# A change to a kernel

A Trainium2 kernel in raw Bass. Each change is traced through the code before it is run; then its result is given, and at the end why.

## The inputs

From the reference program:

~~~python
D_MODEL = 1024
BATCH = 1
SEQ = 1024
DEPTH = 1
DEC_BATCH = 1
DEC_SEQ = 32
PAST_LEN = 512
CHUNK = 64
D_MIX = D_MODEL
D_CONV = D_MIX // 2
CONV_W = 3
N_HEADS = 8
HEAD_DIM = (D_MIX - D_CONV) // N_HEADS
N_KV_HEADS = 2
GROUP = N_HEADS // N_KV_HEADS
IDX_HEADS = 8
IDX_DIM = 64
TOPK_MAX = 256
Q_BLOCK = 128
N_MEM = 256
MEM_HEADS = 4
MEM_HEAD_DIM = D_MODEL // MEM_HEADS
D_FF = 2816
ALPHA = (2.0 * DEPTH) ** 0.25
BETA = (8.0 * DEPTH) ** -0.25
LN_EPS = 1e-5
MIX_SPLITS = (D_CONV, D_CONV, D_CONV, N_HEADS * HEAD_DIM, N_KV_HEADS * HEAD_DIM,
              N_KV_HEADS * HEAD_DIM, IDX_HEADS * IDX_DIM, IDX_DIM, IDX_HEADS)
D_MIX_IN = sum(MIX_SPLITS)
kernel_name = "hybrid_conv_dsa_streaming_step"
_drawn_inputs = setup_inputs
def setup_inputs(seed: int = 0) -> dict:
    key = jax.random.key(seed)
    ks = iter(jax.random.split(key, 40))
    f32 = jnp.float32
    def nrm(shape, scale=1.0):
        return jax.random.normal(next(ks), shape, f32) * scale
    def gain():
        return 1.0 + nrm((DEPTH, D_MODEL), 0.05)
    def bias():
        return nrm((DEPTH, D_MODEL), 0.02)
    return {
        "x_prompt": nrm((BATCH, SEQ, D_MODEL)),
        "x_sample": nrm((DEC_BATCH, DEC_SEQ, D_MODEL)),
        "cache_conv": nrm((DEPTH, DEC_BATCH, CONV_W - 1, D_CONV)),
        "cache_k": nrm((DEPTH, DEC_BATCH, PAST_LEN, N_KV_HEADS, HEAD_DIM)),
        "cache_v": nrm((DEPTH, DEC_BATCH, PAST_LEN, N_KV_HEADS, HEAD_DIM)),
        "cache_idx_k": nrm((DEPTH, DEC_BATCH, PAST_LEN, IDX_DIM)),
        "cache_mem_k": nrm((DEPTH, DEC_BATCH, N_MEM, MEM_HEADS, MEM_HEAD_DIM)),
        "cache_mem_v": nrm((DEPTH, DEC_BATCH, N_MEM, MEM_HEADS, MEM_HEAD_DIM)),
        "mem_prompt": nrm((BATCH, N_MEM, D_MODEL)),
        "ffn1_gate": nrm((DEPTH, D_MODEL, D_FF), D_MODEL ** -0.5),
        "ffn1_up": nrm((DEPTH, D_MODEL, D_FF), D_MODEL ** -0.5),
        "ffn1_down": nrm((DEPTH, D_FF, D_MODEL), BETA * D_FF ** -0.5),
        "ln1_g": gain(), "ln1_b": bias(),
        "w_mix_in": nrm((DEPTH, D_MODEL, D_MIX_IN), D_MODEL ** -0.5),
        "conv_w": nrm((DEPTH, CONV_W, D_CONV), CONV_W ** -0.5),
        "w_mix_out": nrm((DEPTH, D_MIX, D_MODEL), BETA * D_MIX ** -0.5),
        "ln2_g": gain(), "ln2_b": bias(),
        "w_mem_q": nrm((DEPTH, D_MODEL, MEM_HEADS * MEM_HEAD_DIM), D_MODEL ** -0.5),
        "w_mem_k": nrm((DEPTH, D_MODEL, MEM_HEADS * MEM_HEAD_DIM), D_MODEL ** -0.5),
        "w_mem_v": nrm((DEPTH, D_MODEL, MEM_HEADS * MEM_HEAD_DIM), D_MODEL ** -0.5),
        "w_mem_o": nrm((DEPTH, MEM_HEADS * MEM_HEAD_DIM, D_MODEL), BETA * D_MODEL ** -0.5),
        "ln3_g": gain(), "ln3_b": bias(),
        "ffn2_gate": nrm((DEPTH, D_MODEL, D_FF), D_MODEL ** -0.5),
        "ffn2_up": nrm((DEPTH, D_MODEL, D_FF), D_MODEL ** -0.5),
        "ffn2_down": nrm((DEPTH, D_FF, D_MODEL), BETA * D_FF ** -0.5),
        "ln4_g": gain(), "ln4_b": bias(),
    }
def setup_inputs(seed=0):
    import zlib
    import numpy as np
    out = dict(_drawn_inputs(seed))
    spreads = {}
    factors = {'ln2_b': 2.865, 'ln3_b': 2.827, 'ln4_b': 2.93}
    for name, (base, spread) in spreads.items():
        noise = np.random.default_rng([zlib.crc32(name.encode()), seed]).standard_normal(out[name].shape)
        drawn = base * np.exp(spread * noise) if base else spread * noise
        out[name] = __import__('jax').numpy.asarray(drawn.astype(out[name].dtype))
    for name, factor in factors.items():
        out[name] = (out[name] * factor).astype(out[name].dtype)
    return out
~~~

## The kernel

This version passes the check below. Parts that the changes do not touch are left out, as marked.

~~~python
from contextlib import ExitStack
import concourse.bass as bass
from concourse import mybir
F32 = mybir.dt.float32
F32R = mybir.dt.float32r
ALU = mybir.AluOpType
ACT = mybir.ActivationFunctionType
AX_X = mybir.AxisListType.X
P = 128
D = 1024
KD = D // P
F = 2816
SEQ = 1024
DEC = 32
PAST = 512
HALF = SEQ // 2
SKEYS = PAST + DEC
# ... lines 18 to 20 left out
N_MEM = 256
DCONV = 512
KC = DCONV // P
GC = HALF + DEC
# ... lines 25 to 31 left out
CUT = -2.5e38
FAR = -1.0e30
# ... lines 34 to 40 left out
        self.index = index
        self.sample = index == 1
# ... lines 43 to 45 left out
        self.half_tiles = [[0, 1], [2, 3] + ([4] if self.sample else [])]
    def stat_cols(self, h):
        return [min(self.tiles[t][0], self.cols - P) for t in self.half_tiles[h]]
GROUPS = [Group(0), Group(1)]
def score_tiles(g):
    if not g.sample:
        return [(2, 128, 384, 32), (3, 128, 512, 32)]
    return [(t, 128, 128 * (5 + t), 32) for t in range(4)] + [(4, DEC, SKEYS, (SKEYS // 4) // 8)]
def att_tiles(g):
    return [(t, col, rows, SKEYS if rows == DEC else 128 * (4 * g.index + t + 1))
            for t, (col, rows) in enumerate(g.tiles)]
def key_chunks(keys):
    n = (keys + 511) // 512
    return [(k * (keys // n), keys // n) for k in range(n)]
def idx_jobs(g):
# ... lines 61 to 68 stand in the diff
_at = 0
for _g in GROUPS:
    for _t, _r, _n, _k in score_tiles(_g):
        SCORE_AT[(_g.index, _t)] = _at
        _at += _n
SCORE_COLS = _at
# ... lines 75 to 92 left out
        self.p, self.tile, self.name, self.j, self.g, self.half = p, tile, name, j, g, half
        self.nk, self.rows = nk, rows
        self.slot = p % 2
        self.turn = p // 2
        self.col, self.w = (0, g.cols if g else N_MEM) if half is None else g.halves[half]
# ... lines 98 to 116 left out
    def add(self, tile, name, j, g, half, nk, rows=P):
# ... lines 118 to 168 left out
def norm_strands(made, following, norm, alpha):
    last = [pr for pr in made if pr.half == 1][-4:]
    for h, four in ((0, last), (1, [pr for pr in following if pr.half == 0][:4])):
        def at(i, where, *steps):
# ... lines 173 to 188 left out
    for (h, q), at in starts.items():
# ... lines 190 to 193 left out
    for half in (0, 1):
# ... lines 195 to 197 left out
def make_plan():
# ... lines 199 to 202 left out
    def front(g, norm):
# ... lines 204 to 234 left out
        jobs = idx_jobs(g)
# ... lines 236 to 281 left out
        pr.last = pr.tile in seen
# ... lines 283 to 288 left out
MS_AT, MO_AT = {}, {}
# ... lines 290 to 297 left out
ATT_AT = {0: 0, 1: len(att_jobs(GROUPS[0]))}
# ... lines 299 to 307 left out
def encoder_step(nc, ins, outs):
    ctx = ExitStack()
    with ctx:
        at = [(nc.sbuf_base + 31) // 32 * 32]
        def region(size):
            start = at[0]
            at[0] += (size + 31) // 32 * 32
            return start
        def place(name, shape, dtype, offset):
            return nc.alloc_sbuf_tensor_at(name, shape, dtype, offset=offset)
# ... lines 318 to 324 left out
        HH = place("HH", [P, KD, GC], F32R, r_hh)
        HL = place("HL", [P, KD, GC], F32R, r_hl)
# ... lines 327 to 329 left out
        YCL = place("YCL", [P, KC, GC], F32R, r_hl + KC * GC * 4)
        QIS = place("QIS", [P, HEADS, GC], F32R, r_y)
        QA0 = place("QA0", [P, KC, GC], F32, r_hh)
        PT = place("PT", [P, 8, 4, P], F32, r_xl)
        QM = place("QM", [P, KD, GC], F32, r_hh)
# ... lines 335 to 337 left out
        r_kpa = region(SEQ * 4)
        KPA = place("KPA", [P, SEQ], F32, r_kpa)
        MH = place("MH", [P, KD, N_MEM], F32R, r_kpa)
# ... lines 341 to 350 stand in the diff
        KIP = place("KIP", [P, SEQ], F32, r_kip)
        CK = place("CK", [P, 4, 192], F32, r_kip)
        KIS = place("KIS", [P, SKEYS], F32, region(SKEYS * 4))
        r_sc = region(SCORE_COLS * 4)
        SC = place("SC", [P, SCORE_COLS], F32, r_sc)
        QA1 = place("QA1", [P, KC, GC], F32, r_kip)
        assert r_kip + KC * GC * 4 <= r_sc + 4 * SCORE_AT[1, 0]
        MVT = place("MVT", [P, KD, N_MEM], F32, r_sc)
        CMKT = place("CMKT", [P, KD, N_MEM], F32, r_sc + 8192)
        MKTS = place("MKTS", [P, KD, N_MEM], F32, r_sc)
# ... lines 361 to 367 left out
        KVT = place("KVT", [P, 3, GC], F32, r_a)
        PTM = place("PTM", [P, 2, 2, 288], F32, r_a)
        PM = place("PM", [P, 2, 2, N_MEM], F32, r_a + 4608)
        KIC = place("KIC", [P, 2, SEQ], F32R, r_a)
        RB = place("RB", [P, 2, 512], F32, r_hh + KC * GC * 4)
        KISC = place("KISC", [P, 2, SKEYS], F32R, r_hh + KC * GC * 4 + 4096)
# ... lines 374 to 397 left out
        MSQ = place("MSQ", [P, 3], F32, region(32))
        VAR = place("VAR", [P, 3], F32, region(32))
# ... lines 400 to 406 stand in the diff
        TAILP = place("TAILP", [P, KC, 2], F32, region(32))
        TAILS = place("TAILS", [P, KC, 2], F32, region(32))
# ... lines 409 to 424 left out
        TR = ctx.enter_context(nc.psum_tensor("TR", [P, 2, 1024], F32))
        spill_q = [nc.dram_tensor(f"spill_q{i}", [P, KC, GC], F32, kind="Internal").ap() for i in range(2)]
# ... lines 427 to 430 left out
        def sem(name):
            return ctx.enter_context(nc.semaphore(name))
        def sems(name, n=2):
            return [sem(f"{name}{i}") for i in range(n)]
        raw_loaded = sems("raw_loaded")
        hi_split = sem("hi_split")
        lo_split = sem("lo_split")
        product = sem("product")
        product_read = sems("product_read")
        pe_end, act_end, dve_end, pool_end = sem("pe_end"), sem("act_end"), sem("dve_end"), sem("pool_end")
        consts, masks = sem("consts"), sem("masks")
# ... lines 442 to 448 stand in the diff
        xt_stored = sems("xt_stored")
        yt_loaded = sems("yt_loaded")
        yout_stored = sems("yout_stored")
        tails_stored = sem("tails_stored")
        back_done, back_hi, back_lo = sem("back_done"), sem("back_hi"), sem("back_lo")
        first_hi, first_lo = sem("first_hi"), sem("first_lo")
        late_scaled, late_ready = sem("late_scaled"), sem("late_ready")
        residual = sem("residual")
        fwd_done, fwd_read = sem("fwd_done"), sem("fwd_read")
# ... lines 458 to 475 left out
        var_ready, rstd_ready, xt_ready = sem("var_ready"), sem("rstd_ready"), sem("xt_ready")
        multiplied, hidden_hi, hidden_lo = sem("multiplied"), sem("hidden_hi"), sem("hidden_lo")
        added = sem("added")
        dve_step = sem("dve_step")
        tok_done, tok_read = sem("tok_done"), sem("tok_read")
        tok_stored = sems("tok_stored")
        yc_hi, yc_lo = sem("yc_hi"), sem("yc_lo")
        keys_hi, keys_lo = sem("keys_hi"), sem("keys_lo")
        query_hi, query_lo = sem("query_hi"), sem("query_lo")
        idx_done, relu_done, idx_added = sem("idx_done"), sem("relu_done"), sem("idx_added")
        s_done, nm_ready, exp_done, p_ready = sem("s_done"), sem("nm_ready"), sem("exp_done"), sem("p_ready")
        pt_done, pt_read = sem("pt_done"), sem("pt_read")
        o_done, o_hi, o_lo = sem("o_done"), sem("o_hi"), sem("o_lo")
        ms_done, ms_top, ms_exp, mp_ready = sem("ms_done"), sem("ms_top"), sem("ms_exp"), sem("mp_ready")
        mt_done, mt_read = sem("mt_done"), sem("mt_read")
        mo_done, mo_hi = sem("mo_done"), sem("mo_hi")
        mo_lo = sems("mo_lo")
        gb_loaded, ck_loaded, mem_loaded = sem("gb_loaded"), sem("ck_loaded"), sem("mem_loaded")
# ... lines 494 to 497 left out
        def in_psum(pr):
            start = pr.parts[0][0]
            return LIN[0:pr.rows, pr.slot, start:start + pr.w]
        def cols(pr):
            return slice(pr.col, pr.col + pr.w)
        def spread(h, w):
            return TR[:, 0, 512 * h:512 * h + w]
        def pieces_before(g, a):
            earlier = sum(len(p) for p in turn_pieces(GROUPS[0])) if g.sample else 0
# ... lines 507 to 512 stand in the diff
            return 2 if g.sample else 3
        def weights_of(g, a):
            return PR1[1 - a % 8 // 4][:, a % 4, :] if g.sample else PR0[:, a % 8, :]
        def turn_bank(c):
            return (TR[:, 0, 0:512], TR[:, 0, 512:1024], TR[:, 1, 512:1024])[c % 3]
        def bank(k):
            return TR[:, (k % 4) // 2, 512 * (k % 2):512 * (k % 2) + 512]
        def mean_of(h, w):
            return TR[:, 1, 512 * h:512 * h + w]
# ... lines 522 to 559 left out
        def _(pe):
# ... lines 561 to 565 left out
            def linear(prs):
                for pr in prs:
                    if pr.first:
                        pe.wait_ge(lo_split, pr.tile + 1)
                    if pr.turn:
                        pe.wait_ge(product_read[pr.slot], pr.turn)
                lead = prs[0]
# ... lines 573 to 578 left out
                if opens and lead.half == 1:
                    pe.wait_ge(back_lo, LOAD_AT[lead.g.index] + len(lead.g.tiles))
                for c in range(lead.nk):
                    if opens and lead.half == 0 and c % 4 == 0:
                        if c:
                            pe.wait_ge(back_lo, LOAD_AT[lead.g.index] + 2)
                        else:
                            pe.wait_ge(first_lo, 2 * lead.g.index + 2)
                    if c == 4:
                        middle(lead)
                    if c == 6 and len(prs) == 2:
                        middle(prs[1])
                    if lead.name == "mixout" and lead.j == 0:
                        if c == 0:
                            pe.wait_ge(conv_lo_back, 16 * lead.g.index + 16)
# ... lines 594 to 600 stand in the diff
                        low_wait(pe, lead.half, lead.after_norm, c)
                    if lead.name == "memo" and lead.j == 0:
                        if lead.g.sample and lead.half:
                            pe.wait_ge(mo_lo[1], 8 + 5 * (c // 4 + 1))
                        else:
                            pe.wait_ge(mo_lo[lead.half], 8 * lead.g.index + c + 1)
                    for pr in prs:
                        for wt, x in ((WH, hi), (WH, lo), (WL, hi)):
                            for out, col, w in pr.parts:
                                last = pe.matmul(LIN[0:pr.rows, pr.slot, out:out + w], wt[:, pr.tile % RING, c, 0:pr.rows],
# ... lines 611 to 619 left out
            def middle(pr):
                if pr.norm is not None and pr.j == 1:
                    if pr.norm == 0:
                        pe.wait_ge(pt_read, 7)
# ... lines 624 to 648 left out
            def memory_step(g, h, q, step):
                parts = memory_parts(g, h)
                s0, o0 = MS_AT[g.index, h, q], MO_AT[g.index, h, q]
# ... lines 652 to 673 left out
                def values(o):
                    pe.wait_ge(mt_read, s0 + len(parts))
                    k = 4 * (4 * g.index + MEMORY_UNITS.index((h, q))) + o - 2
                    if k >= 0:
                        before = MEMORY_UNITS[k // 4 % 4]
                        pe.wait_ge(mo_lo[before[0]], lows_after(GROUPS[k // 16], *before, k % 4))
                    for mb in range(2):
                        last = pe.matmul(LIN[:, o % 2, 512:768], MV[:, mb, (4 * q + o) * P:(4 * q + o + 1) * P],
                                         PTM[:, mb, o // 2, 0:256], start=(mb == 0), stop=(mb == 1))
                    last.then_inc(mo_done, 1)
# ... lines 684 to 739 left out
            def index_job(g, a):
                t, rows, k0, w, h = idx_jobs(g)[a]
                k = IDX_AT[g.index] + a
                kmat = KISC if rows == DEC else KIC
# ... lines 744 to 818 left out
            for s, (name, g, products) in enumerate(PLAN.segments):
# ... lines 820 to 836 left out
                elif name == "att":
                    s0, o0 = ATT_AT[g.index], ATT_AT[g.index] // 4
                    jobs = att_jobs(g)
                    def scores(p):
                        t, col, rows, keys, kvg, hh = jobs[2 * p]
                        if 2 * p >= ahead(g):
                            pe.wait_ge(nm_ready, s0 + 2 * p + 2 - ahead(g))
                        if not g.sample:
                            pe.wait_ge(queries_loaded, 16)
                        else:
                            pe.wait_ge(next_queries, 16)
# ... lines 848 to 864 stand in the diff
                        for i, (k0, n) in enumerate(turn_pieces(g)[a]):
                            c = pieces_before(g, a) + i
                            pe.wait_ge(pt_read, 7 + max(c - 2, 0))
                            for kb in range(0, n, P):
                                w = min(P, n - kb)
                                last = pe.transpose(turn_bank(c)[0:w, kb:kb + rows],
                                                    weights_of(g, a)[0:rows, k0 + kb:k0 + kb + w], ident[0:rows, 0:rows])
                            last.then_inc(pt_done, 1)
                    def values(q):
                        t, col, rows, keys, kvg, _ = jobs[4 * q]
# ... lines 875 to 888 stand in the diff
                    for p in range(early_pairs(g)):
                        scores(p)
                    for n in range(len(jobs) // 2):
# ... lines 892 to 894 left out
                        if n + early_pairs(g) < len(jobs) // 2:
                            scores(n + early_pairs(g))
                        if n % 2 == 0 and n:
                            values(n // 2 - 1)
# ... lines 899 to 905 stand in the diff
        def _(act):
            moves = [0]
# ... lines 908 to 912 left out
            def move(dst, src):
                act.dma_start(dst, src).then_inc(moved, 16)
                moves[0] += 16
            def all_moved():
                act.wait_ge(moved, moves[0])
            def split_hi(n, after=None):
# ... lines 919 to 924 left out
                act.activation(WH[:, n % RING, 0:nk, 0:width], WRAW[:, n % 2, 0:nk, 0:width], ACT.Copy).then_inc(hi_split, 1)
# ... lines 926 to 928 left out
            def from_feature(b, col, rows, hi):
                act.wait_ge(back_done, b + 1)
                src = TR[:, b % 2, :].rearrange("p (d t) -> p d t", d=KD)[:, :, 0:rows]
                act.activation(hi[:, :, col:col + rows], src, ACT.Copy).then_inc(back_hi, 1)
            def from_feature_part(b, col, part):
# ... lines 934 to 936 left out
                act.activation(XH[:, 4 * part:4 * part + 4, col:col + P], src, ACT.Copy).then_inc((first_hi, back_hi)[part], 1)
# ... lines 938 to 984 left out
            def memory_step(g, h, q, step):
                parts = memory_parts(g, h)
                s0, o0 = MS_AT[g.index, h, q], MO_AT[g.index, h, q]
# ... lines 988 to 1005 left out
                def out_hi(o):
                    act.wait_ge(mo_done, o0 + o + 1)
                    c0 = g.halves[h][0]
                    act.activation(HH[:, 4 * q + o, c0:c0 + 256], LIN[:, o % 2, 512:768], ACT.Copy).then_inc(mo_hi, 1)
# ... lines 1010 to 1026 left out
                if step == 6 and len(parts) == 3:
                    act.wait_ge(mo_done, o0 + 5)
                    act.activation(HH[:, 4 * q:4 * q + 4, HALF:HALF + DEC],
                                   TR[:, 0, 512:512 + 4 * DEC].rearrange("p (o t) -> p o t", o=4), ACT.Copy).then_inc(mo_hi, 1)
            def tokens(g, t):
# ... lines 1032 to 1039 left out
                act.activation(WI[0:rows, t, :], bank(k)[0:rows, 320:328], ACT.Copy, scale=WI_SCALE).then_inc(tok_read, 1)
# ... lines 1041 to 1054 left out
            def key_rows(g, kind, b):
                c0 = g.index * HALF
                j = 0 if kind == "index" else 1
                pr = [pr for pr in PLAN.products if pr.name == "mix" and pr.g is g and pr.j == j and pr.half == 1][0]
                act.wait_ge(product_read[pr.slot], pr.turn + 1)
                if kind == "index":
                    move(KIP[b:b + 64, c0:c0 + HALF], KVT[0:64, 0, 0:HALF])
                    if g.sample:
# ... lines 1063 to 1070 stand in the diff
                        move(KSA[:, PAST:SKEYS], KVT[:, 1, HALF:])
            def spill_residual(g, h):
                c0, w = g.halves[h]
                act.wait_ge(x_hi[h], KD * (g.index + 1))
                act.dma_start(spill_y[g.index][:, :, c0:c0 + w], Y[:, :, c0:c0 + w]).then_inc(y_spilled, 16)
            def spill_queries(g):
                for pr in [pr for pr in PLAN.products if pr.name == "mix" and pr.g is g and pr.kind == "q"]:
                    act.wait_ge(product_read[pr.slot], pr.turn + 1)
                act.dma_start(spill_q[g.index][:, :, 0:g.cols], QX[:, 0:KC, 0:g.cols]).then_inc(queries_spilled, 16)
# ... lines 1080 to 1093 left out
            def index_job(g, a):
                t, rows, k0, w, h = idx_jobs(g)[a]
# ... lines 1096 to 1103 left out
            def memory_turn(k):
                act.wait_ge(pt_done, k + 1)
                act.activation((MKTOK if k < 2 else MV)[:, k % 2, :], TR[:, k % 2, :], ACT.Copy).then_inc(pt_read, 1)
                if k % 2:
                    act.wait_ge(pt_read, k + 1)
# ... lines 1109 to 1114 left out
            def cached_memory(k):
                act.wait_ge(pt_done, k + 5)
                act.activation(CMKT[:, 4 * k:4 * k + 4, :].rearrange("p a b -> p (a b)"), TR[:, k, :], ACT.Copy)\
                    .then_inc(pt_read, 1)
                if k == 1:
                    act.wait_ge(pt_read, 6)
                    move(mem_keys[:, :, :], CMKT[:, :, :])
            def cached_keys():
                act.wait_ge(pt_done, 7)
# ... lines 1124 to 1131 stand in the diff
                if kind == "norm":
                    norm_step(*what)
                elif kind == "memory":
# ... lines 1135 to 1143 left out
                elif kind == "index keys":
                    all_moved()
                    keys = HALF * (current[0].index + 1)
                    act.activation(KIC[:, 0, 0:keys], KIP[:, 0:keys], ACT.Copy).then_inc(keys_hi, 1)
                elif kind == "sample keys":
                    act.wait_ge(query_lo, 2 * HEADS)
                    act.activation(KISC[:, 0, :], KIS[:, :], ACT.Copy).then_inc(keys_hi, 1)
# ... lines 1151 to 1156 left out
                elif kind == "first queries":
                    act.wait_ge(queries_spilled, 32)
                    act.dma_start(QA0[:, :, 0:HALF], spill_q[0][:, :, 0:HALF]).then_inc(queries_loaded, 16)
# ... lines 1160 to 1273 left out
            for s, (name, g, products) in enumerate(PLAN.segments):
# ... lines 1275 to 1330 left out
                elif name == "att":
                    s0, o0 = ATT_AT[g.index], ATT_AT[g.index] // 4
                    jobs = att_jobs(g)
                    def exponent(a):
                        t, col, rows, keys, kvg, hh = jobs[a]
                        q = a % 8
                        act.wait_ge(nm_ready, s0 + a + 1)
                        pr = weights_of(g, a)[0:rows, 0:keys]
                        act.activation(pr, pr, ACT.Exp, bias=NMA[0:rows, q:q + 1], scale=-1.0,
                                       accum_out=RSA[0:rows, q:q + 1]).then_inc(exp_done, 1)
                    def out_hi(q):
                        t, col, rows, keys, kvg, _ = jobs[4 * q]
# ... lines 1343 to 1353 stand in the diff
                            depth = min(n, P)
                            blocks = slice(k0 // P, (k0 + n + P - 1) // P)
                            src = turn_bank(c).rearrange("p (k q) -> p k q", q=P)[0:depth, 0:(n + P - 1) // P, 0:rows]
                            act.activation(PT[0:depth, blocks, slot, 0:rows], src, ACT.Copy).then_inc(pt_read, 1)
# ... lines 1358 to 1361 left out
                    for a in range(len(jobs)):
                        if a + more < len(jobs):
                            exponent(a + more)
# ... lines 1365 to 1371 stand in the diff
        @block.vector
        def _(dve):
            steps = [0]
# ... lines 1375 to 1390 left out
            def low_part_of(b, col, part):
# ... lines 1392 to 1394 left out
                dve.tensor_tensor(lo, src, hi.bitcast(F32), ALU.subtract).then_inc((first_lo, back_lo)[part], 1)
            def first_of(b):
                return b + 1 if b < MEM_AT else b - LOAD_AT[1] + 3
            def first_lows(n):
                while lows[0] < min(n, NT):
# ... lines 1400 to 1402 left out
                    dve.tensor_tensor(WL[:, k % RING, 0:nk, 0:width], WRAW[:, k % 2, 0:nk, 0:width],
                                      WH[:, k % RING, 0:nk, 0:width].bitcast(F32), ALU.subtract).then_inc(lo_split, 1)
                    lows[0] += 1
            lows = [0]
            def index_query(g, h):
                lo, c0 = 64 * (h % 2), g.tiles[score_tiles(g)[0][0]][0]
                dve.wait_ge(query_hi, HEADS * g.index + h + 1)
                dve.tensor_tensor(QIS[64 - lo:128 - lo, h, c0:g.cols], QX[lo:lo + 64, 4 + h // 2, c0:g.cols],
                                  QIS[lo:lo + 64, h, c0:g.cols].bitcast(F32), ALU.subtract).then_inc(query_lo, 1)
            def index_job(g, a):
                t, rows, k0, w, h = idx_jobs(g)[a]
                k = IDX_AT[g.index] + a
                sc = SC[0:rows, SCORE_AT[(g.index, t)] + k0:SCORE_AT[(g.index, t)] + k0 + w]
# ... lines 1416 to 1428 left out
            def select(g):
                tiles = score_tiles(g)
                for k in range(0, len(tiles), 2):
                    pair = tiles[k:k + 2]
                    keys_of = [SC[0:rows, SCORE_AT[(g.index, t)]:SCORE_AT[(g.index, t)] + keys] for t, rows, keys, _ in pair]
                    with dve.Fori(0, pair[0][3]):
                        for i, sc in enumerate(keys_of):
                            dve.max(M8[0:pair[i][1], i, :], sc)
                        dve.drain()
                        for i, sc in enumerate(keys_of):
# ... lines 1439 to 1445 stand in the diff
                dve.wait_ge(fwd_done, k + 1)
                for h in range(2):
# ... lines 1448 to 1455 left out
                dve.scalar_tensor_tensor(buf[0:rows, q, :], src, MVAR[0:rows, q, 0:1], GB[0:rows, 0, :],
                                         ALU.subtract, ALU.mult).then_inc(fwd_read, 1)
# ... lines 1458 to 1461 left out
                dve.scalar_tensor_tensor(buf[0:rows, q, :], buf[0:rows, q, :], RSTD[0:rows, q:q + 1], GB[0:rows, 1, :],
                                         ALU.mult, ALU.add).then_inc(xt_ready, 1)
# ... lines 1464 to 1536 left out
            def memory_step(g, h, q, step):
                parts = memory_parts(g, h)
                s0, o0 = MS_AT[g.index, h, q], MO_AT[g.index, h, q]
# ... lines 1540 to 1554 left out
                def out_lo(o):
                    c0 = g.halves[h][0]
                    dve.wait_ge(mo_hi, o0 + o + 1)
                    dve.tensor_tensor(HL[:, 4 * q + o, c0:c0 + 256], LIN[:, o % 2, 512:768],
                                      HH[:, 4 * q + o, c0:c0 + 256].bitcast(F32), ALU.subtract).then_inc(mo_lo[h], 1)
# ... lines 1560 to 1668 left out
            for s, (name, g, products) in enumerate(PLAN.segments):
# ... lines 1670 to 1692 left out
                elif name == "att":
                    s0, o0 = ATT_AT[g.index], ATT_AT[g.index] // 4
                    jobs = att_jobs(g)
                    def peak(a):
                        t, col, rows, keys, kvg, hh = jobs[a]
                        q = a % 8
                        if (g.index, t) in SCORE_AT:
                            at_ = SCORE_AT[(g.index, t)]
                            mask = SC[0:rows, at_:at_ + keys]
# ... lines 1702 to 1707 stand in the diff
                                dve.wait_ge(tok_stored[i], 48 * ((k + 1 - i) // 2))
                        if g.sample and a == 4:
                            dve.wait_ge(added, ADDED_AT[2, 1])
                        if a >= 8:
                            dve.wait_ge(pt_done, 7 + pieces_before(g, a - 7))
                        dve.tensor_tensor_reduce(
                            weights_of(g, a)[0:rows, 0:keys], score_place(g, a)[0:rows, 0:keys], mask,
                            -ATT_SCALE, 3.0e38, ALU.add, ALU.min, NMA[0:rows, q:q + 1]).then_inc(nm_ready, 1)
                    def out_lo(q):
                        t, col, rows, keys, kvg, _ = jobs[4 * q]
# ... lines 1718 to 1723 stand in the diff
                    def shares(p):
                        _, _, rows, keys, _, _ = jobs[2 * p]
                        q = 2 * p % 8
                        dve.wait_ge(exp_done, s0 + 2 * p + 2)
                        link(dve.reciprocal(RRA[0:rows, q:q + 2], RSA[0:rows, q:q + 2]))
                        for a in (2 * p, 2 * p + 1):
                            pr = weights_of(g, a)[0:rows, 0:keys]
                            dve.tensor_scalar(pr, pr, RRA[0:rows, a % 8:a % 8 + 1], None, ALU.mult).then_inc(p_ready, 1)
                    pairs, early = len(jobs) // 2, early_pairs(g)
# ... lines 1733 to 1738 left out
                    for n in range(pairs):
                        if n + early < pairs:
                            peak(2 * (n + early))
                            peak(2 * (n + early) + 1)
                        if n + 1 < pairs:
# ... lines 1744 to 1750 stand in the diff
        def _(pool):
            def begin(s):
                if barriers(s) and s not in JOINED:
# ... lines 1754 to 1756 left out
            def split_lo(n):
# ... lines 1758 to 1761 left out
                pool.tensor_tensor(WL[:, n % RING, 0:nk, 0:width], WRAW[:, n % 2, 0:nk, 0:width],
                                   WH[:, n % RING, 0:nk, 0:width].bitcast(F32), ALU.subtract).then_inc(lo_split, 1)
            pool.memset(ident[:, :], 0.0).then_inc(consts, 1)
            pool.memset(DM[:, :], 0.0).then_inc(consts, 1)
# ... lines 1766 to 1768 left out
            pool.memset(DM[0:CHUNK, 256 - CHUNK:256], FAR).then_inc(masks, 1)
# ... lines 1770 to 1776 left out
            def move(dst, src):
                pool.dma_start(dst, src).then_inc(spilled, 16)
                moves[0] += 16
# ... lines 1780 to 1823 left out
            def consume_ffn(pr):
                if pr.kind == "up":
                    pool.wait_ge(product_read[pr.slot], pr.turn + 1)
                    pool.tensor_tensor(FP_[:, cols(pr)], FG[:, 0, cols(pr)], FG[:, 1, cols(pr)], ALU.mult).then_inc(multiplied, 1)
# ... lines 1828 to 1830 left out
                    pool.tensor_tensor(HL[:, pr.f, cols(pr)], FP_[:, cols(pr)], HH[:, pr.f, cols(pr)].bitcast(F32),
                                       ALU.subtract).then_inc(hidden_lo, 1)
                    pool.wait_ge(hidden_lo, pr.event)
                elif pr.kind == "down" and pr.half is None:
# ... lines 1835 to 1837 left out
                    pool.wait_ge(product_read[pr.slot], pr.turn + 1)
# ... lines 1839 to 1841 left out
            for s, (name, g, products) in enumerate(PLAN.segments):
                begin(s)
                current[0] = g
                if name == "att":
                    if not g.sample:
                        pool.wait_ge(idx_done, IDX_AT[1] + len(idx_jobs(GROUPS[1])))
                        pool.wait_ge(y_spilled, 64)
                        pool.dma_start(Y[:, :, 0:HALF], spill_y[0][:, :, 0:HALF]).then_inc(residual_back, 16)
                        pool.wait_ge(rest_spilled, 32 * SPILLS)
                        pool.dma_start(HL[:, 0:KC, 0:HALF].bitcast(F32), spill_cl[0][:, :, 0:HALF]).then_inc(conv_lo_back, 16)
                        for t, (col, rows) in enumerate(g.tiles):
                            pool.wait_ge(s_done, 8 * t + 8)
# ... lines 1854 to 1859 stand in the diff
                        pool.dma_start(Y[:, :, :], spill_y[1][:, :, :]).then_inc(residual_back, 16)
                        pool.dma_start(HL[:, 0:KC, :].bitcast(F32), spill_cl[1][:, :, :]).then_inc(conv_lo_back, 16)
                        pool.dma_start(HH[:, 0:KC, :].bitcast(F32), spill_ch[1][:, :, :]).then_inc(conv_hi_back[0], 16)
                elif name == "chain":
# ... lines 1864 to 1870 stand in the diff
                        for pr in prs:
                            if pr.norm is not None:
                                statistics(pr)
# ... lines 1874 to 1908 left out
~~~

## The check

Each version is built for the chip and then run in the instruction-level simulator with its race detector on. The run must end, and the outputs must be finite and agree with the reference within bounds. A version can fail by a data race, a semaphore race, a deadlock, NaN or inf, wrong values, a read of memory that it has not written, or a refusal by the build. The simulator fills memory that was never written with NaN and refuses most reads of bytes that still belong to an earlier tile. The race detector takes semaphore waits and drains, with what follows from them, as order. Queue order serves between TensorE's matmuls and transposes, except in the row-tile case below; on another engine it does not order a compute instruction's write after an earlier compute instruction's read, whatever the distance. It also counts as data races, when nothing orders them, two engines on one PSUM bank and 32-partition quadrant, reads included; two matmuls from different row tiles of one tiling mode into one bank and quadrant; and two Pool instructions in which different Q7 cores both read or both write the same 16 partitions, the cores being counted from each operand's start partition. A wait on an engine's compute instruction covers its earlier compute instructions. Most reads of SBUF or PSUM bytes last written under another tensor's name are refused, padding included.

## Change 1, to the kernel above

~~~diff
--- before.py
+++ after.py
@@ -61,8 +61,9 @@
     chunks = [(t, rows, k0, w) for t, rows, keys, _ in score_tiles(g) for k0, w in key_chunks(keys)]
     return [(*chunk, h) for c in range(0, len(chunks), 2) for h in range(HEADS) for chunk in chunks[c:c + 2]]
 def att_jobs(g):
-    return [(t, col, rows, keys, kvg, hh) for t, col, rows, keys in att_tiles(g)
+    jobs = [(t, col, rows, keys, kvg, hh) for t, col, rows, keys in att_tiles(g) if rows == P
             for kvg in range(2) for hh in range(4)]
+    return jobs + [(4, HALF, 4 * DEC, SKEYS, kvg, None) for kvg in range(2)] if g.sample else jobs
 def turn_pieces(g):
     return [[(k0, min(512, keys - k0)) for k0 in range(0, keys, 512)] for _, _, _, keys, _, _ in att_jobs(g)]
 SCORE_AT = {}
@@ -341,10 +342,9 @@
         ML = place("ML", [P, KD, N_MEM], F32R, r_kpa + KD * N_MEM * 4)
         KPB = place("KPB", [P, SEQ], F32, region(SEQ * 4))
         KSA = place("KSA", [P, SKEYS], F32, region(SKEYS * 4))
-        KSB = place("KSB", [P, SKEYS], F32, region(SKEYS * 4))
         VP = place("VP", [P, 8, P], F32, region(SEQ * 4))
+        VS = place("VS", [P, 5, P], F32, region(5 * P * 4))
         assert at[0] >= r_kpa + 2 * KD * N_MEM * 4
-        VS = place("VS", [P, 5, P], F32, region(5 * P * 4))
         MKT = place("MKT", [P, KD, N_MEM], F32, region(KD * N_MEM * 4))
         MV = place("MV", [P, 2, D], F32, region(2 * D * 4))
         r_kip = region(SEQ * 4)
@@ -400,7 +400,9 @@
         INV = place("INV", [P, 3], F32, region(32))
         GCOL = place("GCOL", [P, 3, KD], F32, region(96))
         BCOL = place("BCOL", [P, 3, KD], F32, region(96))
-        DM = place("DM", [P, 256], F32, region(1024))
+        r_dm = region(1024)
+        DM = place("DM", [P, 256], F32, r_dm)
+        QS = place("QS", [P, 4 * DEC], F32, r_dm)
         WI = place("WI", [P, 5, 8], F32, region(160))
         CW = place("CW", [P, 3, KC], F32, region(64))
         CPREV = place("CPREV", [P, KC, 2], F32, region(32))
@@ -442,7 +444,8 @@
         moved, spilled = sem("moved"), sem("spilled")
         y_spilled, rest_spilled = sem("y_spilled"), sem("rest_spilled")
         queries_spilled, queries_loaded = sem("queries_spilled"), sem("queries_loaded")
-        next_queries = sem("next_queries")
+        next_queries, sample_queries = sem("next_queries"), sem("sample_queries")
+        selected, mask_spread = sem("selected"), sem("mask_spread")
         residual_back, conv_lo_back = sem("residual_back"), sem("conv_lo_back")
         conv_hi_back = sems("conv_hi_back", 4)
         xt_loaded = sems("xt_loaded", 4)
@@ -507,6 +510,8 @@
             return earlier + sum(len(p) for p in turn_pieces(g)[:a])
         def ahead(g):
             return 2 if g.sample else 4
+        def outputs(g):
+            return 9 if g.sample else 8
         def score_place(g, a):
             return LIN[:, a % 2, :] if g.sample else LIN[:, (a % 4) // 2, 512 * (a % 2):512 * (a % 2) + 512]
         def early_pairs(g):
@@ -594,7 +599,7 @@
                             for t in [0] if lead.g.sample else lead.g.half_tiles[lead.half]:
                                 pe.wait_ge(conv_hi_back[t], 16 * lead.g.index + 16)
                         if c == KC:
-                            pe.wait_ge(o_lo, ATT_AT[lead.g.index] // 4 + 2 * (lead.g.half_tiles[lead.half][-1] + 1))
+                            pe.wait_ge(o_lo, ATT_AT[lead.g.index] // 4 + (4, 8 + lead.g.index)[lead.half])
                     if lead.kind == "down" and lead.j == 0:
                         pe.wait_ge(hidden_lo, PLAN.hidden_done[lead.which, lead.g.index, lead.part, c, lead.half])
                     if lead.after_norm is not None and lead.pair:
@@ -848,17 +853,42 @@
                         if p == 0:
                             for pr in PLAN.segments[s - 1][2][-2:]:
                                 pe.wait_ge(product_read[pr.slot], pr.turn + 1)
+                        if t == 4:
+                            sample_scores(p)
+                            return
                         for k0 in range(0, keys, 512):
                             w = min(512, keys - k0)
                             for odd in range(2):
                                 h, lo = 4 * kvg + hh + odd, 64 * odd
                                 same = (kvg == 0) == (lo == 0)
-                                kmat = (KSA if same else KSB) if rows == DEC else (KPA if same else KPB)
+                                kmat = KPA if same else KPB
                                 mm = pe.matmul(score_place(g, 2 * p + odd)[0:rows, k0:k0 + w],
                                                (QA1 if g.sample else QA0)[lo:lo + 64, h // 2, col:col + rows],
                                                kmat[lo:lo + 64, k0:k0 + w], start=True, stop=True)
                                 if k0 + w == keys:
                                     mm.then_inc(s_done, 1)
+                    def sample_scores(p):
+                        pe.wait_ge(sample_queries, 64)
+                        for k0 in range(0, SKEYS, 512):
+                            w = min(512, SKEYS - k0)
+                            for kvg in range(2):
+                                mm = pe.matmul(score_place(g, 2 * p + kvg)[:, k0:k0 + w], QS[64 * kvg:64 * kvg + 64, :],
+                                               KSA[64 * kvg:64 * kvg + 64, k0:k0 + w], start=True, stop=True)
+                                if k0 + w == SKEYS:
+                                    mm.then_inc(s_done, 1)
+                    def sample_values():
+                        pe.wait_ge(pt_read, 7 + pieces_before(g, len(jobs)))
+                        pe.wait_ge(o_lo, o0 + 8)
+                        nb = (SKEYS + P - 1) // P
+                        for kvg in range(2):
+                            for kb in range(nb):
+                                w = min(P, SKEYS - kb * P)
+                                for odd in range(2):
+                                    last = pe.matmul(TR[64 * odd:64 * odd + 64, 1, 64 * kvg:64 * kvg + 64],
+                                                     VS[0:w, kb, 64 * kvg:64 * kvg + 64],
+                                                     PT[0:w, kb, kvg, 64 * odd:64 * odd + 64],
+                                                     start=(kb == 0), stop=(kb == nb - 1))
+                        last.then_inc(o_done, 1)
                     def turn(a):
                         t, col, rows, keys, kvg, hh = jobs[a]
                         pe.wait_ge(p_ready, s0 + a + 1)
@@ -875,14 +905,13 @@
                         pe.wait_ge(pt_read, 7 + pieces_before(g, 4 * q + 4))
                         if q:
                             pe.wait_ge(o_lo, o0 + q)
-                        vmat = VS if rows == DEC else VP
                         nb = (keys + P - 1) // P
                         for kb in range(nb):
                             w = min(P, keys - kb * P)
                             for odd in range(2):
                                 last = pe.matmul(TR[64 * odd:64 * odd + 64, 1, 0:2 * rows]
                                                  .rearrange("p (a b) -> p a b", a=2),
-                                                 vmat[0:w, kb, 64 * kvg:64 * kvg + 64],
+                                                 VP[0:w, kb, 64 * kvg:64 * kvg + 64],
                                                  PT[0:w, kb, 2 * odd:2 * odd + 2, 0:rows],
                                                  start=(kb == 0), stop=(kb == nb - 1))
                         last.then_inc(o_done, 1)
@@ -899,7 +928,10 @@
                         if n:
                             turn(2 * n)
                             turn(2 * n + 1)
-                    values(len(jobs) // 4 - 1)
+                    if g.sample:
+                        sample_values()
+                    else:
+                        values(len(jobs) // 4 - 1)
                 if s + 1 not in JOINED:
                     pe.drain().then_inc(pe_end, 1)
         @block.scalar
@@ -1063,8 +1095,6 @@
                         move(KIS[b:b + 64, PAST:SKEYS], KVT[0:64, 0, HALF:])
                 else:
                     move(KPB[b:b + 64, c0:c0 + HALF], KVT[64 - b:128 - b, 1, 0:HALF])
-                    if g.sample:
-                        move(KSB[b:b + 64, PAST:SKEYS], KVT[64 - b:128 - b, 1, HALF:])
                     if b == 0:
                         move(KPA[:, c0:c0 + HALF], KVT[:, 1, 0:HALF])
                     elif g.sample:
@@ -1124,8 +1154,6 @@
                 act.activation(KSA[:, 0:PAST], TR[:, 0, 0:PAST], ACT.Copy)
                 act.activation(KIS[0:64, 0:PAST], TR[0:64, 1, 0:PAST], ACT.Copy).then_inc(pt_read, 1)
                 act.wait_ge(pt_read, 7)
-                move(KSB[0:64, 0:PAST], KSA[64:128, 0:PAST])
-                move(KSB[64:128, 0:PAST], KSA[0:64, 0:PAST])
                 move(KIS[64:128, 0:PAST], KIS[0:64, 0:PAST])
             def take_up(strand):
                 kind, *what = strand
@@ -1343,11 +1371,15 @@
                         act.wait_ge(o_done, o0 + q + 1)
                         if o0 + q == 0:
                             act.wait_ge(idx_added, IDX_AT[1] + len(idx_jobs(GROUPS[1])))
+                        if q == 8:
+                            o = TR[:, 1, 0:4 * DEC].rearrange("p (a b) -> p a b", a=4)
+                            act.activation(HH[:, 4:8, HALF:GC], o, ACT.Copy).then_inc(o_hi, 1)
+                            return
                         o = TR[:, 1, 0:2 * rows].rearrange("p (a b) -> p a b", a=2)
                         act.activation(HH[:, 4 + 2 * kvg:6 + 2 * kvg, col:col + rows], o, ACT.Copy).then_inc(o_hi, 1)
                     def turned(a):
                         t, col, rows, keys, kvg, hh = jobs[a]
-                        slot = (0, 2, 1, 3)[hh]
+                        slot = kvg if t == 4 else (0, 2, 1, 3)[hh]
                         for i, (k0, n) in enumerate(turn_pieces(g)[a]):
                             c = pieces_before(g, a) + i
                             act.wait_ge(pt_done, 7 + c + 1)
@@ -1365,7 +1397,7 @@
                         if a % 4 == 0 and a:
                             out_hi(a // 4 - 1)
                         turned(a)
-                    out_hi(len(jobs) // 4 - 1)
+                    out_hi(outputs(g) - 1)
                     all_moved()
                 if s + 1 not in JOINED:
                     act.drain().then_inc(act_end, 1)
@@ -1439,7 +1471,9 @@
                             dve.match_replace(sc, M8[0:pair[i][1], i, :], sc, TAKEN)
                         dve.drain()
                     for sc in keys_of:
-                        dve.tensor_scalar(sc, sc, CUT, FAR, ALU.is_gt, ALU.mult)
+                        last = dve.tensor_scalar(sc, sc, CUT, FAR, ALU.is_gt, ALU.mult)
+                if g.sample:
+                    last.then_inc(selected, 1)
             def last_norm(k, t, rows, buf, stored):
                 q = t % 2
                 src = TR[0:rows, q, :]
@@ -1702,6 +1736,8 @@
                         else:
                             mask = DM[:, 256 - keys:256]
                         dve.wait_ge(s_done, s0 + a + 1)
+                        if t == 4:
+                            dve.wait_ge(mask_spread, 48)
                         if s0 + a == 4:
                             k = TOK_AT[1] + len(GROUPS[1].tiles)
                             for i in range(2):
@@ -1718,6 +1754,11 @@
                         dve.wait_ge(o_hi, o0 + q + 1)
                         if o0 + q == 0:
                             dve.wait_ge(rest_spilled, 32 * SPILLS)
+                        if q == 8:
+                            o = TR[:, 1, 0:4 * DEC].rearrange("p (a b) -> p a b", a=4)
+                            dve.tensor_tensor(HL[:, 4:8, HALF:GC], o, HH[:, 4:8, HALF:GC].bitcast(F32), ALU.subtract)\
+                                .then_inc(o_lo, 1)
+                            return
                         o = TR[:, 1, 0:2 * rows].rearrange("p (a b) -> p a b", a=2)
                         dve.tensor_tensor(HL[:, 4 + 2 * kvg:6 + 2 * kvg, col:col + rows], o,
                                           HH[:, 4 + 2 * kvg:6 + 2 * kvg, col:col + rows].bitcast(F32), ALU.subtract)                            .then_inc(o_lo, 1)
@@ -1744,7 +1785,7 @@
                             shares(n + 1)
                         if n % 2 == 0 and n:
                             out_lo(n // 2 - 1)
-                    out_lo(len(jobs) // 4 - 1)
+                    out_lo(outputs(g) - 1)
                 if s + 1 not in JOINED:
                     dve.drain().then_inc(dve_end, 1)
         @block.gpsimd
@@ -1854,6 +1895,11 @@
                             pool.dma_start(HH[:, 0:KC, col:col + rows].bitcast(F32), spill_ch[0][:, :, col:col + rows])\
                                 .then_inc(conv_hi_back[t], 16)
                     else:
+                        pool.wait_ge(selected, 1)
+                        at_ = SCORE_AT[1, 4]
+                        for k in range(1, 4):
+                            pool.dma_start(SC[DEC * k:DEC * k + DEC, at_:at_ + SKEYS], SC[0:DEC, at_:at_ + SKEYS])\
+                                .then_inc(mask_spread, 16)
                         pool.wait_ge(added, ADDED_AT[2, 1])
                         move(spill_y[0][:, :, 0:HALF], Y[:, :, 0:HALF])
                         all_moved()
@@ -1864,7 +1910,14 @@
                     for prs in paired(products):
                         if prs[0].name == "ffn" and prs[0].which == 2 and not g.sample and prs[0].part == 1 \
                                 and prs[0].kind == "down" and prs[0].j == 0:
-                            pool.dma_start(QA1[:, :, :], spill_q[1][:, :, :]).then_inc(next_queries, 16)
+                            pool.dma_start(QA1[:, :, 0:HALF], spill_q[1][:, :, 0:HALF]).then_inc(next_queries, 16)
+                            pool.wait_ge(nm_ready, ATT_AT[1])
+                            for kvg in range(2):
+                                for odd in range(2):
+                                    pool.dma_start(QS[64 * kvg:64 * kvg + 64, 64 * odd:64 * odd + 64]
+                                                   .rearrange("p (a b) -> p a b", a=2),
+                                                   spill_q[1][64 * odd:64 * odd + 64, 2 * kvg:2 * kvg + 2, HALF:GC])\
+                                        .then_inc(sample_queries, 16)
                         for pr in prs:
                             for strand in pr.mid:
                                 take_up(strand)
~~~

### Trace

1. Hunks in order.
- `att_jobs`: the sample tile's 8 jobs become 2 of 128 rows, one per kvg, with hh None.
- Placement: KSB goes. VS moves before the assert. VP slides down.
- QS is laid on DM's first 512 bytes.
- Semaphores: `sample_queries`, `selected` and `mask_spread` are new.
- `outputs(g)` is 9 or 8, and the mixout wait uses (4, 8 + index).
- PE: `sample_scores` (LIN) and `sample_values` (TR[:,1], VS, PT) are new. `values` keeps VP only.
- ACT: KSB moves go. `out_hi(8)` is new and PT slot = kvg.
- DVE: `select` increments `selected`. Peak waits on `mask_spread`. `out_lo(8)` is new.
- Pool: three SC copies, QA1 narrowed to 512 columns, four QS loads.

2. Job counts. Group 0 has 32 jobs, so ATT_AT[1] = 32 and o0 = 8 for group 1. Group 1 has 4·8 + 2 = 34 jobs and 17 pairs; jobs 32 and 33 are kvg 0 and 1. On PE, `if n % 2 == 0 and n: values(n // 2 - 1)` gives values(0) at n=2 and values(7) at n=16, then `sample_values`. On ACT, a=4 gives out_hi(0) and a=32 gives out_hi(7), then `out_hi(outputs(g) - 1)` = 8. DVE gives out_lo 0..7 at n=2..16, then 8. Group 0 has 16 pairs: 0..6 in the loop, then 7. Totals for o_done, o_hi and o_lo are 8 + 9 = 17. Mixout waits 8 + 4 and 8 + 9 in group 1, 4 and 8 in group 0. All are reachable and none is short.

3. Do heads land rightly? QS[64kvg+d, 64odd+32a+q] comes from spill_q[1][64odd+d, 2kvg+a, 512+q], which is head 4kvg+2a+odd. KSA rows 64kvg hold kv head kvg, as the old `same` test chose KSA for kvg 0 at lo 0. The product row is 64odd+32a+q. After the transpose PT holds that index in its last dim. `sample_values` puts odd on partitions 64odd and columns 64kvg+32a+q. `"p (a b) -> p a b", a=4` reads chunk 2kvg+a, stored at HH chunk 4+2kvg+a, the same place as the former `4 + 2 * kvg`. The mapping is consistent.

4. LIN banks. `score_place(g, 32)` is LIN slot 0 and 33 is slot 1. Row tile 0 writes slot 0 only and row tile 64 writes slot 1 only, so no two row tiles share a bank there. Each piece (512 + 32) stays within a bank. Before the write, `nm_ready, s0 + 2 * p + 2 - ahead(g)` = s0+32 means peaks 30 and 31 have read both slots.

5. Could the `sample_values` groups clear one another? For kvg 0 the odd groups write partitions 0-63 and 64-127, which are separate quadrants. The Trainium skill's PSUM page limits a first matmul's clearing to bank × quadrants written, so interleaving odd is safe. kvg 1 starts after kvg 0's kb=4 and clears bits, not data, at other columns. K is 128 for four blocks and 32 for the last, always from partition 0, so the row position stays at 0. Before writing TR[:,1], `o_lo, o0 + 8` means out_lo(7) has read it, and out_lo(7) itself waited for out_hi(7).

6. PT and turns. Each sample job has pieces 512 and 32. The short piece writes PT[0:32, 4, kvg, 0:128], and the values read w=32 there. turned(32) follows out_hi(7), which waited on o_done 16, so values(7) has finished with slot 0; turned(33) on slot 1 likewise. `pt_read, 7 + pieces_before(g, len(jobs))` covers all 4 new pieces. weights_of(32), weights_of(33) are PR1[1][:,0] and [:,1]; peak waits for the transposes of jobs up to 24 and 25 before overwriting.

7. Can this circulate into a deadlock? DVE peaks 32 and 33 come at n=14 with early 2. They need scores(16), issued by PE at n=14, which needs peaks 30 and 31 (n=13). They need turns 24 and 25 (PE n=12). p_ready 33 and 34 come from shares(16) at DVE n=15, before out_lo(7). PE values(7) precedes turn(32) and needs only turned(31). No cycle appears. The ACT constant `more` is left out, but its loop is guarded by `a + more < len(jobs)`.

8. Mask rows. SCORE_AT[1,0] = 384+512 = 896, and tile 4 begins at 896+640+768+896+1024 = 4224, byte 16896. CMKT ends at byte 16384 of r_sc and QA1 stops below column 896, so rows 32-127 hold no printed alias. `select` steps k=0,2,4 over five tiles; its last `tensor_scalar` is tile 4's and increments `selected`. Pool waits 1, copies rows 0:32 to 32, 64 and 96, and each adds 16. Peak waits 48, the full total, so no partial count can pass. Row 32k+q gets query q's mask, matching step 3.

9. QS over DM. Does a DM read survive the overwrite? Group 1's tiles 0..4 are all in SCORE_AT, so its peaks read SC. Group 0's tiles 0 and 1 read DM, and `pool.wait_ge(nm_ready, ATT_AT[1])` = 32 waits for every group 0 peak. That wait also carries `queries_spilled, 32` through queries_loaded, PE scores and s_done, so spill_q[1] is complete. PE waits `sample_queries, 64` = 4·16. All 128 columns and 128 partitions of QS are written under QS. The DMA shapes are [64, 2, 32] on both sides, fp32, with partitions in dim 0.

10. Narrowed QA1: the remaining scores read col 0..511 only. Removed KSB moves: `moves[0]` is counted at issue, so all_moved shrinks with them. The KSA move remains under `elif g.sample`.

11. Placement. From r_kpa: KPA 0-4096, KPB to 8192, KSA to 10368, VP to 14464, VS to 17024. The assert needs 16384 and holds. Formerly VS started at 16640, outside MH/ML; now bytes 14464-16384 of ML alias VS blocks 0..3. If the cached values arrive before ML's last read, this is a race. The lines that load VS and those that use ML are left out. KSA, also under ML, is written in `cached_keys` after turn 7, but that orders KSA, not VS. The suspicion stays open; no printed line closes it or proves it.

12. Later readers. DVE's out_lo(8) and ACT's out_hi(8) share the TR bank in order through o_hi. HH[:, 4:8, 512:544] was covered by four former outputs; one write covers the same columns.

13. Weighing: the new counts, head mapping, PSUM order and mask copy close. The riskiest new access is QS over DM, closed by `pool.wait_ge(nm_ready, ATT_AT[1])`. The one open place is VS beneath ML, which would show as a data race. On the printed lines the forecast is a pass, with that doubt kept.

Verdict before the run: it passes the check (chance of passing: 62 in 100).

### Result

The version failed with a data race.

~~~text
RaceCondition: Single-core race (core 0)
READ(ML_66) without proper synchronization with prior op WRITE(VS_70) that updates moved to 16, but this READ only waited on moved >= 0. The prior op is SDMA packets on HWDGE queue of Activation (qActDynamicHW) engines 0,1,2,3,4,5,6,7,8,9,10,11,12,13,14,15 (#8 on engine 0).
Prior Instruction I-18980 : ACT DMACopy out=[dt.float32@VS_70_set:[[640, 128], [1, 128]]] in=[dt.float32@in_cache_v_set:[[128, 128], [1, 128]]] queue=qActDynamicHW mode=Copy oob_is_err=True cce_op=AluOpType.bypass single_packet=False ant_dge_precooked=True  update:S[moved]+=16
Current Instruction I-1652 :  PE Matmult out=[dt.float32@LIN_set+1024:[[2048, 128], [1, 256]]] in=[dt.float32r@ML_66_set+1536:[[2048, 128], [1, 256]], dt.float32r@WH_62_set+1792:[[4096, 128], [1, 128]]] start_tensor_calc=False stop_tensor_calc=False tile_size=(128, 128) tile_position=(0, 0) 
~~~

## Trying a fix

Step 11 found this fault. The current instruction, I-1652, is PE's read of `ML_66`; the prior one, I-18980, is an Activation DMA into `VS_70` raising `moved` to 16. The read waited only on `moved >= 0`. `VS` must start beyond `ML`, at byte 16384 from `r_kpa`.

~~~diff
--- before.py
+++ after.py
@@ -344,6 +344,7 @@
         KSA = place("KSA", [P, SKEYS], F32, region(SKEYS * 4))
         VP = place("VP", [P, 8, P], F32, region(SEQ * 4))
+        region(r_kpa + 2 * KD * N_MEM * 4 - at[0])
+        assert at[0] >= r_kpa + 2 * KD * N_MEM * 4
         VS = place("VS", [P, 5, P], F32, region(5 * P * 4))
-        assert at[0] >= r_kpa + 2 * KD * N_MEM * 4
         MKT = place("MKT", [P, KD, N_MEM], F32, region(KD * N_MEM * 4))
         MV = place("MV", [P, 2, D], F32, region(2 * D * 4))
~~~

The gap is 16384 - 14464 = 1920 bytes, a multiple of 32, so `VS` starts exactly where `ML` ends and the reported overlap disappears. `VS` ends at 18944, against 19200 before the change, so space still suffices. `VP` stays lower under `ML`, as the change put it, and its left-out writes likely follow the last `ML` read. The new sample attention path could still hold a fault that this one hid, but its printed counts and mappings close. Chance of passing: 80 in 100.

The patched version passed the check.

The run confirms that, with `VS` at 16384 from `r_kpa`, the race is gone and no further fault is found; the patched version was not run on a chip. The patch cures the overlap and adds no wait. It gives up 1920 of the 2176 bytes that removing `KSB` freed. The forecast's word on `VP` guesses at left-out writes. `VP` stays lowered under `ML`, where the run reported no race.

## Why change 1 failed

The assert before `VS` used to guard this placement. It stood where `VS` began, at 16640, and demanded at least 16384. After the change it stood past `VS`, where 17024 passes and says nothing about where `VS` starts.

The Trainium skill's DMA page says that only the completion semaphore at its full count shows that a DMA's data has landed, and the reported read waited for none of that count. A wait for it before this read would not let both tensors keep their bytes, since `VS` and `ML` share them; the uses must be kept apart by place, or one tensor written only after the last use of the other. A chip would be harmed too (not run): the cached values can replace `ML` bytes before the matmul reads them.

The trace in hindsight. Step 11 computed the overlap correctly, but also said "The assert needs 16384 and holds" and "The suspicion stays open". Step 13 forecast a pass with that doubt kept. What went unasked was what the assert had protected. Step 1 recorded "VS moves before the assert" without drawing anything from it.

In the printed passing code the assert stood directly before `VS` and left `KPA`, `KPB`, `KSA`, `KSB` and `VP` above it. That placement marks `VS`, unlike those, as a tensor to be kept clear of `MH` and `ML`. Left in place it would have tested 14464 against 16384 and stopped the build. Its move past `VS` was the sign that the guarded condition was now false. No printed wait orders `VS` after `ML` either.

A recount of the other steps, including the 34 jobs, the `o_lo` totals, the `SC` offsets and the `QS` waits, finds two slips, neither of which bears on the fault. Step 12 says that four former outputs covered `HH[:, 4:8, 512:544]`; the sample tile's 8 former jobs gave two outputs, one per 4 jobs, each covering two of the four chunks. Step 7 says that `values(7)` needs only `turned(31)`; it also waits for `out_lo(6)` through `pe.wait_ge(o_lo, o0 + q)`, which closes no cycle. The pass of the patched version shows no second fault.

To carry over. When removing a buffer moves later ones down and an assert moves past an allocation, test the assert's old condition at its old place: here it held the start of `VS` beyond `ML`, and a failing old condition means an overlap that the old layout excluded. It needs a gap or another placement that keeps the two tensors apart, unless waits already there or added order their uses, so that one is written only after the last use of the other.
